# PSUM placement in the last expert phase: running row sums moved into PSUM banks, and the first-half expert scores packed to make room

A Trainium2 kernel in raw Bass, reviewed for correctness before it was run.

## The reference

~~~python
import jax, jax.numpy as jnp
from jax import lax
import numpy as np
D_MODEL = 1024
BATCH = 1
SEQ = 512
DEPTH = 1
D_MIX = D_MODEL
CONV_CH = D_MIX // 2
CONV_GROUPS = 8
CONV_K = 3
ATT_HEADS = 8
ATT_W = D_MIX - CONV_CH
HEAD_DIM = ATT_W // ATT_HEADS
Q_BLOCK = 128
PROJ_COLS = 3 * CONV_CH + 3 * ATT_W + ATT_HEADS
PEER_HEADS = 8
N_KEYS = 128
N_EXPERTS = N_KEYS * N_KEYS
PEER_TOPK = 16
D_KEY = 256
TOKEN_CHUNK = 128
EPS = 1e-6
kernel_name = "hymba_conv_fox_peer_adaln_block"
def rms_norm(x, g):
    xf = x.astype(jnp.float32)
    y = xf * lax.rsqrt(jnp.mean(xf * xf, axis=-1, keepdims=True) + EPS)
    return (y * g.astype(jnp.float32)).astype(x.dtype)
def modulate(h, shift, scale):
    return h * (1 + scale[:, None, :]) + shift[:, None, :]
def short_gated_conv(conv_b, conv_c, conv_h, conv_w):
    z = conv_c * conv_h
    kern = conv_w.reshape(CONV_K, 1, CONV_CH)
    zc = lax.conv_general_dilated(z, kern, window_strides=(1,), padding=[(CONV_K - 1, 0)],
                                  dimension_numbers=('NWC', 'WIO', 'NWC'),
                                  feature_group_count=CONV_CH)
    return conv_b * zc
def forgetting_attention(q, k, v, log_f):
    _, S_, _, hd = q.shape
    Ft = jnp.cumsum(log_f, axis=1).transpose(0, 2, 1)
    scale = hd ** -0.5
    outs = []
    for i in range(S_ // Q_BLOCK):
        st = i * Q_BLOCK
        en = st + Q_BLOCK
        logits = jnp.einsum('bqhd,bkhd->bhqk', q[:, st:en], k[:, :en]) * scale
        bias = Ft[:, :, st:en, None] - Ft[:, :, None, :en]
        mask = jnp.arange(en)[None, :] <= jnp.arange(st, en)[:, None]
        logits = jnp.where(mask, logits + bias, -jnp.inf)
        p = jax.nn.softmax(logits, axis=-1)
        outs.append(jnp.einsum('bhqk,bkhd->bqhd', p, v[:, :en]))
    return jnp.concatenate(outs, axis=1)
def peer_ffn(h, w_q, sk1, sk2, eu, ev):
    B_, S_, D = h.shape
    q = (h @ w_q).astype(jnp.float32).reshape(B_, S_, PEER_HEADS, 2, D_KEY // 2)
    s1 = jnp.einsum('bshd,nd->bshn', q[..., 0, :], sk1.astype(jnp.float32))
    s2 = jnp.einsum('bshd,nd->bshn', q[..., 1, :], sk2.astype(jnp.float32))
    v1, i1 = lax.top_k(s1, PEER_TOPK)
    v2, i2 = lax.top_k(s2, PEER_TOPK)
    cand_s = (v1[..., :, None] + v2[..., None, :]).reshape(B_, S_, PEER_HEADS, PEER_TOPK * PEER_TOPK)
    cand_i = (i1[..., :, None] * N_KEYS + i2[..., None, :]).reshape(B_, S_, PEER_HEADS, PEER_TOPK * PEER_TOPK)
    top_s, pos = lax.top_k(cand_s, PEER_TOPK)
    eidx = jnp.take_along_axis(cand_i, pos, axis=-1)
    g = jax.nn.softmax(top_s, axis=-1)
    n_chunks = (B_ * S_) // TOKEN_CHUNK
    hc = h.reshape(n_chunks, TOKEN_CHUNK, D)
    ic = eidx.reshape(n_chunks, TOKEN_CHUNK, PEER_HEADS * PEER_TOPK)
    gc = g.reshape(n_chunks, TOKEN_CHUNK, PEER_HEADS * PEER_TOPK)
    def chunk(args):
        ht, it, gt = args
        u = eu[it]
        a = jax.nn.gelu(jnp.einsum('ckd,cd->ck', u, ht).astype(jnp.float32), approximate=False) * gt
        return jnp.einsum('ck,ckd->cd', a.astype(ht.dtype), ev[it])
    out = lax.map(chunk, (hc, ic, gc))
    return out.reshape(B_, S_, D)
def setup_inputs(seed: int = 0) -> dict:
    key = jax.random.key(seed)
    ks = jax.random.split(key, 17)
    nrm = jax.random.normal
    f32 = jnp.float32
    return {
        "x": nrm(ks[0], (BATCH, SEQ, D_MODEL), f32),
        "c": nrm(ks[1], (BATCH, D_MODEL), f32),
        "w_ada": nrm(ks[2], (DEPTH, D_MODEL, 6 * D_MODEL), f32) * (0.5 * D_MODEL ** -0.5),
        "b_ada": 0.01 * nrm(ks[3], (DEPTH, 6 * D_MODEL), f32),
        "norm1_g": 1.0 + 0.02 * nrm(ks[4], (DEPTH, D_MODEL), f32),
        "w_in": nrm(ks[5], (DEPTH, D_MODEL, PROJ_COLS), f32) * D_MODEL ** -0.5,
        "b_fgate": jax.random.uniform(ks[6], (DEPTH, ATT_HEADS), f32, 1.0, 4.0),
        "conv_w": nrm(ks[7], (DEPTH, CONV_K, CONV_CH), f32) * CONV_K ** -0.5,
        "q_norm_g": 1.0 + 0.02 * nrm(ks[8], (DEPTH, HEAD_DIM), f32),
        "k_norm_g": 1.0 + 0.02 * nrm(ks[9], (DEPTH, HEAD_DIM), f32),
        "w_out": nrm(ks[10], (DEPTH, D_MIX, D_MODEL), f32) * D_MIX ** -0.5,
        "norm2_g": 1.0 + 0.02 * nrm(ks[11], (DEPTH, D_MODEL), f32),
        "w_peer_q": nrm(ks[12], (DEPTH, D_MODEL, PEER_HEADS * D_KEY), f32) * D_MODEL ** -0.5,
        "sub_keys_1": nrm(ks[13], (DEPTH, N_KEYS, D_KEY // 2), f32) * (D_KEY // 2) ** -0.5,
        "sub_keys_2": nrm(ks[14], (DEPTH, N_KEYS, D_KEY // 2), f32) * (D_KEY // 2) ** -0.5,
        "expert_u": nrm(ks[15], (DEPTH, N_EXPERTS, D_MODEL), f32) * D_MODEL ** -0.5,
        "expert_v": nrm(ks[16], (DEPTH, N_EXPERTS, D_MODEL), f32) * 0.5,
    }
def reference(x, c, w_ada, b_ada, norm1_g, w_in, b_fgate, conv_w, q_norm_g, k_norm_g,
              w_out, norm2_g, w_peer_q, sub_keys_1, sub_keys_2, expert_u, expert_v):
    B_, S_, _ = x.shape
    cuts = [CONV_CH, 2 * CONV_CH, 3 * CONV_CH, 3 * CONV_CH + ATT_W,
            3 * CONV_CH + 2 * ATT_W, 3 * CONV_CH + 3 * ATT_W]
    for l in range(DEPTH):
        mod = jax.nn.silu(c) @ w_ada[l] + b_ada[l]
        sh1, sc1, g1, sh2, sc2, g2 = jnp.split(mod, 6, axis=-1)
        h = modulate(rms_norm(x, norm1_g[l]), sh1, sc1)
        p = h @ w_in[l]
        cb, cc, ch, q, k, v, fg = jnp.split(p, cuts, axis=-1)
        y_conv = short_gated_conv(cb, cc, ch, conv_w[l])
        q = rms_norm(q.reshape(B_, S_, ATT_HEADS, HEAD_DIM), q_norm_g[l]).astype(jnp.float32)
        k = rms_norm(k.reshape(B_, S_, ATT_HEADS, HEAD_DIM), k_norm_g[l]).astype(jnp.float32)
        v = v.reshape(B_, S_, ATT_HEADS, HEAD_DIM).astype(jnp.float32)
        log_f = jax.nn.log_sigmoid((fg + b_fgate[l]).astype(jnp.float32))
        y_att = forgetting_attention(q, k, v, log_f).reshape(B_, S_, ATT_W).astype(x.dtype)
        y = jnp.concatenate([y_conv, y_att], axis=-1) @ w_out[l]
        x = x + g1[:, None, :] * y
        h2 = modulate(rms_norm(x, norm2_g[l]), sh2, sc2)
        y2 = peer_ffn(h2, w_peer_q[l], sub_keys_1[l], sub_keys_2[l], expert_u[l], expert_v[l])
        x = x + g2[:, None, :] * y2
    return x
_drawn_inputs = setup_inputs
def setup_inputs(seed=0):
    import zlib
    import numpy as np
    out = dict(_drawn_inputs(seed))
    spreads = {}
    factors = {'b_ada': 3.659,
     'norm1_g': 4.715,
     'q_norm_g': 64.0,
     'k_norm_g': 64.0,
     'norm2_g': 39.632,
     'b_fgate': 16.799}
    for name, (base, spread) in spreads.items():
        noise = np.random.default_rng([zlib.crc32(name.encode()), seed]).standard_normal(out[name].shape)
        drawn = base * np.exp(spread * noise) if base else spread * noise
        out[name] = __import__('jax').numpy.asarray(drawn.astype(out[name].dtype))
    for name, factor in factors.items():
        out[name] = (out[name] * factor).astype(out[name].dtype)
    return out
~~~

## The kernel before

This version passed the check below.

Parts that the change does not touch are left out, as marked.

~~~python
from contextlib import ExitStack
import concourse.bass as bass
from concourse import mybir
F32 = mybir.dt.float32
F32R = mybir.dt.float32r
BF16 = mybir.dt.bfloat16
U32 = mybir.dt.uint32
ALU = mybir.AluOpType
ACT = mybir.ActivationFunctionType
AX = mybir.AxisListType
P = 128
D = 1024
T = 512
DK = D // P
TT = T // P
HEADS = 8
HD = 64
CT = 4
TOPK = 16
NK = 128
PH = 8
EPS = 1e-6
LOWEST = -3.0e38
MASKED = -1.0e30
RING = 4
LINE = 1024
AREA = 107 * 1024 + 256
C_V, C_Q, C_CONV, C_OUT, C_PEER, C_U, C_E = 0, 4, 12, 24, 32, 48, 176
ADA = 48
LATE_PARTS = (2, 4, 5, 3)
HEAD_TILES = (2, 2, 4, 2, 2, 4, 2, 2)
OUT_TILES = (2, 2, 2, 2, 2, 1, 1, 0)
ADA_RING = 2
ADA_SUMMED = (7, 8)
TOK_GROUP = 8
TOK_BLOCK = 32
GROUP = 4
HALF = T // 2
PAIR = TT // 2
ROWS = 10
COEFS = 4
COEF_RING = 8
BEHIND = 5
POOL_LO = 2
PAIRED = 2
U_A2, U_T, U_B, U_C = 31, 33, 36, 100
BODY_CHUNKS = 16
BODY_GROUPS = 8
GROUPS = HALF // TOK_GROUP
BLOCKS = HALF // TOK_BLOCK
TAKE_GROUPS = 8
SCORE_RING = 3
DECAY_RING = 4
SM_C, SM_BADA, SM_G1, SM_G2, SM_CW, SM_GQ, SM_GK, SM_BF = 0, 8, 56, 64, 72, 84, 85, 86
SM_N = SM_BF + 1
def build(nc, x_t, small, w_fg, sub_keys, w_ada, w_front, out_t):
    gelu_dram = nc.dram_tensor("gelu_spill", (NK, P, HALF), F32).ap()
    decay_dram = nc.dram_tensor("decay_rows", (HEADS, T), F32).ap()
    gate_dram = nc.dram_tensor("gate_spill", (NK // GROUP, P, BLOCKS, GROUP * TOK_BLOCK), F32).ap()
    with ExitStack() as ctx:
        def sb(name, shape, dt):
            return ctx.enter_context(nc.sbuf_tensor(name, shape, dt))
        def sem(name):
            return ctx.enter_context(nc.semaphore(name))
# ... lines 65 to 136 left out
        picked = at("picked", 8, [P, 3, T], F32)
        slots = at("slots", 14, [P, 2, HALF], F32)
        gate_hi = at("gate_hi", 16, [P, HALF], F32R)
        gate_lo = at("gate_lo", 17, [P, HALF], F32R)
        cand = at("cand", 38, [P, PH, TOPK * TOPK], F32)
        cand_b = at("cand_b", 46, [P, PH, TOPK * TOPK], F32)
        hit = at("hit", 54, [P, 2, TOPK, PH * TOPK], BF16)
        slot_of = at("slot_of", 94, [P, TOPK, PH * TOPK], BF16)
        best = at("best", 99, [P, PH, TOPK], F32)
        pos = at("pos", 99.5, [P, PH * TOPK], U32)
        pos_ab = at("pos_ab", 100, [P, 2, PH * TOPK], U32)
        pos_of = at("pos_of", 101, [P, 2, PH * TOPK], BF16)
        esum = at("esum", 101.5, [P, 2, TT * PH], F32)
        gout = at("gout", 0, [P, RING, HALF], F32)
        same_key = at("same_key", 18, [P, 2, TOK_GROUP, NK], BF16)
        onehot = at("onehot", 38, [P, 2, TOK_GROUP, 3 * NK], F32R)
        gblock = at("gblock", 62, [P, 2, NK * TOK_BLOCK], F32)
        values_in = at("values_in", 62, [P, RING, D], F32)
        gates = at("gates", 78, [P, 2, BLOCKS, GROUP * TOK_BLOCK], F32)
        prod = at("prod", 4, [P, RING, HALF], F32)
        value = at("value", 22, [P, PAIRED, D], F32)
        rows = [at(f"rows{m}", (14, 18, 30, 34, 38, 42, 46, 50, 54, 58)[m], [P, D], F32) for m in range(ROWS)]
        acc = at("acc", 86, [P, PAIR, D], F32)
        coef = at("coef", 94, [P, PAIR, P], F32)
        gate_of = at("gate_of", 95, [P, PAIR, P], F32)
        expert = at("expert", 102, [P, 3, HALF], F32)
        row_at = at("row_at", 105, [P, HALF], U32)
        coef_at = at("coef_at", 106, [P, HALF], U32)
        token = sb("token", [P, PAIR], F32)
        zero = sb("zero", [P, 1], F32)
        ps = ctx.enter_context(nc.psum_tensor("ps", [P, 8, 512], F32))
        second_v = ps[:, 4, 0:PH * TOPK].rearrange("p (h b) -> p h b", b=TOPK)
        index_of = ps[:, 4, PH * TOPK:3 * PH * TOPK].rearrange("p (k a h) -> p k a h", k=2, h=PH)
        tok = ps[:, 5, 0:4 * TAKE_GROUPS * TOK_GROUP].rearrange("p (m n) -> p m n", m=4)
        raw_loaded = [sem(f"raw_loaded{s}") for s in range(RING)]
        hi_ready = sem("hi_ready")
        lo_ready = sem("lo_ready")
        chunk_used = sem("chunk_used")
        small_in = sem("small_in")
        x_in = sem("x_in")
        wfg_in = sem("wfg_in")
        keys_in = sem("keys_in")
        consts = sem("consts")
        exp_c = sem("exp_c")
        silu_ready = sem("silu_ready")
        ada1_in = [sem(f"ada1_in{k}") for k in range(2 * DK)]
        ada1_summed = sem("ada1_summed")
        ada1_done = sem("ada1_done")
        ada2_in = [sem(f"ada2_in{k}") for k in range(ADA_RING)]
        ada2_used = sem("ada2_used")
        adasum_done = sem("adasum_done")
        mod_ready = sem("mod_ready")
        sq_ready = sem("sq_ready")
        sq_summed = sem("sq_summed")
        sq_added = sem("sq_added")
        ss_ready = sem("ss_ready")
        eps_ready = sem("eps_ready")
        std_ready = sem("std_ready")
        hraw_ready = sem("hraw_ready")
        ahi_ready = sem("ahi_ready")
        hfull_ready = sem("hfull_ready")
        alo_first_ready = sem("alo_first_ready")
# ... lines 199 to 264 left out
        QK_BANKS = (0, 1, 2, 7)
# ... lines 266 to 296 left out
        def _(sp):
# ... lines 298 to 364 left out
            for c in range(C_OUT + RING + DK, C_U + 7):
                load_front(c)
            def u_step(e, q, s, again=None):
                if again is None:
                    load(C_U + 7 + e, (s + 3) % RING, C_U + 4 + e)
                elif again < 6:
                    load_again(again, again)
                sp.wait_ge(gelu_done, e + 3)
                sp.dma_start(gelu_dram[e], gout[:, s, :]).then_inc(gelu_stored[s], 16)
            def gate_store(b, buf):
                sp.wait_ge(scat_added, 8 * b + 10)
# ... lines 376 to 389 left out
            for e in range(U_C, NK):
                u_step(e, e // RING, e % RING, again=e - (NK - 7) if e >= NK - 7 else None)
                if e == U_C + 10:
# ... lines 393 to 396 left out
                    for f in range(RING):
                        values_load(f, f)
            def v_step(e, s, chunk=True, values=True, group=None):
                if chunk:
                    load_again(e + 6, s + 6)
# ... lines 402 to 420 left out
        def _(pool):
# ... lines 422 to 428 left out
            g.iota(iota_key[:, :], [[1, NK]], base=0, channel_multiplier=0,
                   allow_small_or_imprecise_dtypes=True).then_inc(consts, 1)
            g.iota(iota_slot[:, :], [[1, TOPK]], base=0, channel_multiplier=0,
                   allow_small_or_imprecise_dtypes=True).then_inc(consts, 1)
            pool.wait_ge(consts, 8)
            g.affine_select(out=ident[:, :], in_=ident[:, :], compare_op=ALU.not_equal, fill=1.0, base=0,
# ... lines 435 to 448 left out
            g.iota(token[:, :], [[P, PAIR]], base=0, channel_multiplier=1,
                   allow_small_or_imprecise_dtypes=True).then_inc(token_ready, 1)
            pool.wait_ge(token_ready, 1)
            for c in range(RING):
# ... lines 453 to 472 left out
            def fetch_row(m):
                n, t, slot = m // PAIR, m % PAIR, m % ROWS
                if m >= ROWS:
                    pool.wait_ge(row_added, m - ROWS + 1)
                g.indirect_dma_start(rows[slot][:, :], None, w_front.rearrange("c p n -> (c p) n"),
                                     bass.IndirectOffsetOnAxis(row_at[:, t * P + n:t * P + n + 1], 0))\
# ... lines 479 to 501 left out
        def _(act):
# ... lines 503 to 642 left out
            def u_step(e, q, s):
                split(None, (s + 3) % RING, q + (C_U // RING + 1 + (s >= 1)), e + C_U)
                act.wait_ge(chunk_used, e + (C_U + 1))
                act.wait_ge(gelu_stored[s], 16 * (q + 1))
                a.activation(gout[:, s, :], ps[:, 6 + s % 2, 0:HALF], ACT.Gelu).then_inc(gelu_done, 1)
            with act.Fori(0, U_A2 // RING) as i:
                for s in range(RING):
                    u_step(i * RING + s, i, s)
            def weights_exp(pair):
                act.wait_ge(topk_done, pair + 1)
                some = slice(pair * HALF, (pair + 1) * HALF)
                a.activation(picked[:, 2, some], picked[:, 2, some], ACT.Exp).then_inc(gate_exp, 1)
            for e in range(U_A2 // RING * RING, U_B):
                u_step(e, e // RING, e % RING)
                if e == U_A2:
                    weights_exp(0)
                if e == U_T + 1:
                    act.wait_ge(slots_done, 1)
                    a.activation(gate_hi[:, :], ps[:, 2, 0:HALF], ACT.Copy).then_inc(gate_hi_ready, 1)
            def take_scatter(g, s):
                for half in range(2):
# ... lines 664 to 670 left out
                            act.wait_ge(gate_stored[j // GROUP % 2], 16 * (i * (BODY_GROUPS // GROUP // 2) + (j // GROUP // 2 + 1)))
                        take_scatter(i * BODY_GROUPS + j, j)
            with act.Fori(U_C // RING, NK // RING - 1) as i:
                for s in range(RING):
                    u_step(i * RING + s, i, s)
            def again_split(e, q, s):
                act.wait_ge(raw_loaded[s], 16 * (q + (C_E // RING + 1)))
                if isinstance(e, int) and e < PAIRED:
                    act.wait_ge(chunk_used, C_E + e - RING + 1)
                else:
                    act.wait_ge(chunk_used, e + (C_E - PAIRED + 1))
                a.activation(whi[:, s % PAIRED, :], raw[:, s, :], ACT.Copy).then_inc(hi_ready, 1)
            def value_take(e, q, s):
                act.wait_ge(values_loaded[s], 16 * (q + 1))
                if not isinstance(e, int) or e >= PAIRED:
                    act.wait_ge(values_used, e - (PAIRED - 1))
                a.activation(value[:, s % PAIRED, :], values_in[:, s, :], ACT.Copy).then_inc(values_ready, 1)
            def u_last(e):
                act.wait_ge(chunk_used, e + (C_U + 1))
                act.wait_ge(gelu_stored[e % RING], 16 * (e // RING + 1))
                a.activation(gout[:, e % RING, :], ps[:, 6 + e % 2, 0:HALF], ACT.Gelu).then_inc(gelu_done, 1)
            def v_step(e, q, s, chunk=True, take=True):
                act.wait_ge(chunk_used, e + (C_E + 1))
                if not isinstance(e, int) or e >= RING:
                    act.wait_ge(prod_ready, e - (RING - 1))
                else:
                    act.wait_ge(gelu_stored[s], 16 * (NK // RING + 1))
                a.activation(gout[:, s, :], ps[:, 6 + s % 2, 0:HALF], ACT.Gelu).then_inc(gelu_done, 1)
                if chunk:
                    again_split(e + PAIRED, q + (s + PAIRED) // RING, (s + PAIRED) % RING)
                if take:
                    value_take(e + 1, q + (s + 1) // RING, (s + 1) % RING)
            u_step(NK - RING, NK // RING - 1, 0)
            for e in range(NK - RING + 1, NK):
                if e < NK - 1:
                    again_split(e - (NK - RING + 1), 0, e - (NK - RING + 1))
                u_last(e)
            value_take(0, 0, 0)
            for e in range(RING):
                v_step(e, 0, e)
                if e == 1:
                    weights_exp(1)
            with act.Fori(1, NK // RING - 1) as i:
                for s in range(RING):
                    v_step(i * RING + s, i, s)
            for e in range(NK - RING, NK):
                v_step(e, e // RING, e % RING, chunk=e + PAIRED < NK, take=e + 1 < NK)
        @block.vector
        def _(dve):
            v = nc.vector
            v.memset(eps[:, :], EPS).then_inc(eps_ready, 1)
            v.memset(zero[:, :], 0.0).then_inc(zero_ready, 1)
            dve.wait_ge(exp_c, 1)
            v.tensor_scalar_add(silu[:, 1, :], silu[:, 0, :], 1.0)
            dve.drain()
            v.reciprocal(silu[:, 2, :], silu[:, 1, :])
            v.tensor_scalar(gqs[:, :], sm[:, SM_GQ:SM_GQ + 1], float(HD) ** -0.5, None, ALU.mult)
            dve.drain()
            v.tensor_tensor(silu[:, 0, :], sm[:, SM_C:SM_C + DK], silu[:, 2, :], ALU.mult).then_inc(silu_ready, 1)
            def add_square(k):
                dve.wait_ge(sq_ready, DK + k + 1)
                if k == 0:
                    v.tensor_copy(sqsum[:, :], sq2[:, 0, :]).then_inc(sq_added, 1)
                else:
                    dve.drain()
                    v.tensor_tensor(sqsum[:, :], sqsum[:, :], sq2[:, k % 2, :], ALU.add).then_inc(sq_added, 1)
            def norm_reciprocal(n):
                dve.wait_ge(std_ready, n + 1)
                v.reciprocal((rstd, rstd2)[n][:, :], (std[:, 0, :], std2[:, :])[n])
            def make_hraw(n, k):
# ... lines 741 to 744 left out
                v.scalar_tensor_tensor((hraw, hraw2)[n][:, k % 2, :], xt[:, k, :], gs[:, n, k:k + 1],
                                       (rstd, rstd2)[n][:, :],
                                       ALU.mult, ALU.mult).then_inc(hraw_ready, 1)
            def make_alo(n, k, part):
                dve.wait_ge(ahi_ready, n * DK + k + 1)
                v.scalar_tensor_tensor(alo[:, k, :], (hraw, hraw2)[n][:, k % 2, :], sh(part, k),
                                       ahi[:, k, :].bitcast(F32),
                                       ALU.add, ALU.subtract).then_inc(alo_ready, 1)
            def modulated(n, part, first, beyond):
                for k in range(first, beyond + 1):
                    if k < beyond:
                        make_hraw(n, k)
                    if k > first and (n, k - 1) >= (0, DK // 2):
                        make_alo(n, k - 1, part)
            def ada_term(total, k, tile, ready):
                if k == 0:
                    ins = v.tensor_scalar(total, tile, silu[:, 0, 0:1], None, ALU.mult)
                else:
                    ins = v.scalar_tensor_tensor(total, tile, silu[:, 0, k:k + 1], total, ALU.mult, ALU.add)
                if ready is not None:
                    ins.then_inc(ready, 1)
            def take_mod(n, done, bank=7):
                first = LATE_PARTS[n] * DK
                dve.wait_ge(adasum_done, done)
                v.tensor_tensor(mod[:, first:first + DK], ps[:, bank, first:first + DK],
                                sm[:, SM_BADA + first:SM_BADA + first + DK], ALU.add).then_inc(mod_ready, 1)
            def first_ada(half, k):
                dve.wait_ge(ada1_in[half * DK + k], 16)
# ... lines 773 to 775 left out
            def first_mod(half):
# ... lines 777 to 779 left out
                v.tensor_tensor(columns(mod[:, 0:2 * DK]), columns(ps[:, 7, 0:2 * DK]),
                                columns(sm[:, SM_BADA:SM_BADA + 2 * DK]), ALU.add).then_inc(mod_ready, 1)
                dve.drain()
                k0 = half * DK // 2
# ... lines 784 to 818 left out
            def head_normed(i):
# ... lines 820 to 823 left out
                if i >= CT:
                    v.scalar_tensor_tensor(kn[:, i % CT, :], ps[:, QK_BANKS[i % 4], :], sm[:, SM_GK:SM_GK + 1], rstd[:, :],
                                           ALU.mult, ALU.mult).then_inc(qk_ready, 1)
                    return
                for b in range(2):
# ... lines 829 to 837 left out
            def conv_part(n):
                i = n // 3
                if n % 3 == 1:
                    dve.wait_ge(cgate_ready, i + 1)
                    dve.wait_ge(chunk_used, C_CONV + n + 1)
                    v.tensor_tensor(zbuf[:, 2:T + 2], ps[:, conv_bank(n), :], cgate[:, :], ALU.mult).then_inc(z_ready, 1)
                    dve.drain()
                    w = [sm[:, SM_CW + 3 * i + k:SM_CW + 3 * i + k + 1] for k in range(3)]
# ... lines 846 to 850 left out
                elif n % 3 == 2:
                    dve.wait_ge(chunk_used, C_CONV + n + 1)
                    v.tensor_tensor(yconv[:, :], ps[:, conv_bank(n), :], taps[:, :], ALU.mult).then_inc(yconv_ready, 1)
            def conv_lo(n):
                i = n // 3
# ... lines 856 to 871 left out
            for h in range(HEADS + 1):
                b = h % 2
                if h < HEADS:
# ... lines 875 to 883 left out
                    dve.drain()
                    v.tensor_scalar(stat[:, b, 1, :], stat[:, b, 0, :], -1.0, None, ALU.mult).then_inc(max_ready, 1)
                if h >= 3 and h % 2 == 1:
                    heads_lo(h // 2 - 1)
# ... lines 888 to 941 left out
            v.tensor_copy(slot_of[:, :, :], iota_slot[:, :].unsqueeze(2).to_broadcast([P, TOPK, PH * TOPK]))
            def pick_experts(t, last=False):
                values = top_v[:, t, :, :].rearrange("p (h s) a -> p h s a", s=2)
                v.tensor_copy(second_v, values[:, :, 1, :])
# ... lines 946 to 1003 left out
            for k in range(2):
                v.tensor_copy(slots[:, k, :], ps[:, k, 0:HALF]).then_inc(slots_taken, 1)
            dve.wait_ge(gate_hi_ready, 1)
            v.tensor_tensor(gate_lo[:, :], ps[:, 2, 0:HALF], gate_hi[:, :].bitcast(F32), ALU.subtract)\
# ... lines 1008 to 1017 left out
            def make_onehots(g, s):
                dve.wait_ge(scat_done, g * 2 + 2)
                wide = [P, TOK_GROUP, NK]
                tokens = slice(s * TOK_GROUP, (s + 1) * TOK_GROUP)
                first, second, hi, lo = (tok[:, m, tokens].unsqueeze(2).to_broadcast(wide) for m in range(4))
                key = iota_key[:, :].unsqueeze(1).to_broadcast(wide)
                same, o = same_key[:, s % 2, :, :], onehot[:, s % 2, :, :]
                v.tensor_tensor(same, key, first, ALU.is_equal)
                v.tensor_tensor(o[:, :, 0:NK], key, second, ALU.is_equal)
                dve.drain()
                v.tensor_tensor(o[:, :, NK:2 * NK], same, hi, ALU.mult)
                v.tensor_tensor(o[:, :, 2 * NK:3 * NK], same, lo, ALU.mult).then_inc(onehot_ready, 1)
            def add_lo(g, s):
                for half in range(2):
                    dve.wait_ge(scat_hi_taken, g * 2 + (half + 1))
                    v.tensor_tensor(group_gates(s, half), group_gates(s, half), group_sums(1, half), ALU.add)\
                     .then_inc(scat_added, 1)
            def scatter_steps(i, final=False):
                for s in range(TAKE_GROUPS):
                    if s + 1 < TAKE_GROUPS:
# ... lines 1038 to 1045 left out
            with dve.Fori(0, takes - 1) as i:
                scatter_steps(i)
            scatter_steps(takes - 1, final=True)
            dve.wait_ge(scat_done, 4 + 2 * GROUPS)
            pick_experts(2)
            pick_experts(3, last=True)
            fetched = [picked[:, k, HALF:T] for k in range(3)]
            dve.wait_ge(token_ready, 1)
            v.scalar_tensor_tensor(expert[:, 0, :], fetched[0], float(NK), fetched[1], ALU.mult, ALU.add)
            dve.drain()
            v.tensor_scalar(expert[:, 1, :], expert[:, 0, :], float(C_E * P), None, ALU.add)
            for t in range(PAIR):
                some = slice(t * P, (t + 1) * P)
                v.tensor_scalar(expert[:, 2, some], expert[:, 0, some], float(HALF), token[:, t:t + 1], ALU.mult, ALU.add)
            dve.drain()
            v.tensor_copy(row_at[:, :], expert[:, 1, :])
            v.tensor_copy(coef_at[:, :], expert[:, 2, :]).then_inc(places_ready, 1)
            def make_prod(e):
                g, s = e // GROUP, e % GROUP
                dve.wait_ge(gelu_done, NK + 3 + e)
                if s == 0:
                    dve.wait_ge(gate_in[g % 2], 16 * (g // 2 + 1))
                if e >= PAIRED:
                    dve.wait_ge(values_used, e - PAIRED + 1)
                v.tensor_tensor(prod[:, e % PAIRED, :].rearrange("p (b t) -> p b t", t=TOK_BLOCK),
                                gout[:, e % RING, :].rearrange("p (b t) -> p b t", t=TOK_BLOCK),
                                gates[:, g % 2, :, s * TOK_BLOCK:(s + 1) * TOK_BLOCK], ALU.mult).then_inc(prod_ready, 1)
            def again_lo(e):
                dve.wait_ge(hi_ready, C_E + e + 1)
                v.tensor_tensor(wlo[:, e % PAIRED, :], raw[:, e % RING, :], whi[:, e % PAIRED, :].bitcast(F32),
                                ALU.subtract).then_inc(u_lo_ready, 1)
            def scale_coefs(b):
                dve.wait_ge(coef_in[b % COEF_RING], 16 * PAIR * COEFS * (b // COEF_RING + 1))
                some = slice(b * COEFS, (b + 1) * COEFS)
                v.tensor_tensor(coef[:, :, some], coef[:, :, some], gate_of[:, :, some], ALU.mult)
                dve.drain()
            def add_rows(n):
                if n % COEFS == 0:
                    scale_coefs(n // COEFS)
                for t in range(PAIR):
                    m = n * PAIR + t
                    dve.wait_ge(row_in[m % ROWS], 16 * (m // ROWS + 1))
                    row, factor = rows[m % ROWS][:, :], coef[:, t, n:n + 1]
                    if n == 0:
                        v.tensor_scalar(acc[:, t, :], row, factor, None, ALU.mult).then_inc(row_added, 1)
                    else:
                        v.scalar_tensor_tensor(acc[:, t, :], row, factor, acc[:, t, :], ALU.mult, ALU.add)\
                         .then_inc(row_added, 1)
            def rows_done(e):
                return max(0, e - BEHIND) * NK // (NK - BEHIND)
            for e in range(NK):
                make_prod(e)
                if e + PAIRED < NK:
                    again_lo(e + PAIRED)
                if e == 3:
                    weights_normed(1)
                    dve.drain()
                    v.tensor_copy(gate_of[:, :, :].rearrange("p t n -> p (t n)"), fetched[2])
                    dve.drain()
                for n in range(rows_done(e), rows_done(e + 1)):
                    dve.drain()
                    add_rows(n)
            for j in range(DK):
                dve.wait_ge(out_done, j // 2 + 1)
                for f in range(2):
                    total = ps[:, 4 * f + j // 2, j % 2 * HALF:(j % 2 + 1) * HALF]
                    x_j = xt[:, j, f * HALF:(f + 1) * HALF]
                    v.scalar_tensor_tensor(x_j, total, sh(5, j), x_j, ALU.mult, ALU.add).then_inc(out_ready, 1)
        @block.tensor
        def _(pe):
            mm = nc.tensor.matmul
            pe.sem_inc(scat_done, 4)
            def column(k):
                return slice(k * P, (k + 1) * P)
            def product(out, pairs):
                for n, ((shi, slo), (mhi, mlo)) in enumerate(pairs):
                    mm(out, shi, mhi, start=n == 0, stop=False)
                    mm(out, shi, mlo, start=False, stop=False)
                    last = mm(out, slo, mhi, start=False, stop=n == len(pairs) - 1)
                return last
            def weights(slot, k):
                return whi[:, slot, column(k)], wlo[:, slot, column(k)]
            def project(c, out, hi, lo):
                pe.wait_ge(lo_ready, c + 1)
                product(out, [(weights(c % RING, k), (hi[:, k, :], lo[:, k, :])) for k in range(DK)])\
                    .then_inc(chunk_used, 1)
            def project_as_ready(chunks, outs, hi, lo, waits):
                for n, (k, hi_wait, lo_wait) in enumerate(waits):
                    def lo_product(c, out):
                        last = mm(out, weights(c % RING, k)[0], lo[:, k, :], start=False, stop=n == DK - 1)
                        if n == DK - 1:
                            last.then_inc(chunk_used, 1)
                    pe.wait_ge(*(lo_wait if n else hi_wait))
                    for c, out in zip(chunks, outs):
                        if n == 0:
                            pe.wait_ge(lo_ready, c + 1)
                        wh, wl = weights(c % RING, k)
                        mm(out, wh, hi[:, k, :], start=n == 0, stop=False)
                        mm(out, wl, hi[:, k, :], start=False, stop=False)
                        if n:
                            lo_product(c, out)
                    if n == 0:
                        pe.wait_ge(*lo_wait)
                        for c, out in zip(chunks, outs):
                            lo_product(c, out)
            def modulation(total, first, bank=7):
                for k in range(total.shape[-1] // P):
                    n = first + k
                    last = mm(ps[:, bank, n:n + 1], total[:, column(k)], ones[:, 0:1], start=True, stop=True)
                return last
            def late_modulation(n, total=adasum2, bank=7):
                pe.wait_ge(ada2_used, (n + 1) * DK)
                modulation(total, LATE_PARTS[n] * DK, bank).then_inc(adasum_done, 1)
            def first_modulation(half):
                rest = range(ADA_SUMMED[half], DK)
# ... lines 1161 to 1199 left out
            def head_squares(i):
                pe.wait_ge(qsq_lo_ready, i + 1)
                out = ps[:, 3 + i % 2, :]
                mm(out, head_ones_r[:, :], qsq_hi[:, i % 2, :], start=True, stop=False)
                mm(out, head_ones_r[:, :], qsq_lo[:, i % 2, :], start=False, stop=True).then_inc(qss_ready, 1)
            for i in range(2 * CT):
                if i < 3:
# ... lines 1207 to 1275 left out
                    pe.wait_ge(x_updated, j - 1)
                project(C_OUT + j, ps[:, j % 2, :], yhi, ylo)
            pe.wait_ge(mod_ready, 4)
            late_modulation(3, total=adasum3)
            pe.wait_ge(sq_added, DK - 1)
            mm(ps[:, 2, :], ones[:, :], sqsum[:, :], start=True, stop=False)
            pe.wait_ge(sq_ready, 2 * DK)
            mm(ps[:, 2, :], ones[:, :], sq2[:, (DK - 1) % 2, :], start=False, stop=True).then_inc(ss_ready, 1)
            late_modulation(2, bank=6)
            def key_scores(c):
                pe.wait_ge(pq_taken, c + 1)
                if c >= 2:
                    pe.wait_ge(scores_taken, c - 1)
                for t in range(TT):
                    last = mm(ps[:, 2 + c % 2, column(t)], pq[:, c % 2, column(t)], keys[:, c % 2, :],
                              start=True, stop=True)
                last.then_inc(scores_done, 1)
            pe.wait_ge(keys_in, 16)
            project_as_ready([C_PEER, C_PEER + 1], [ps[:, 0, :], ps[:, 1, :]], ahi, alo,
                             [(k, (ahi_ready, DK + k + 1), lo_parts(1, k)) for k in range(DK)])
            key_scores(0)
            for c in range(2, 2 * PH):
                pe.wait_ge(pq_taken, c - 1)
                project(C_PEER + c, ps[:, c % 2, :], ahi, alo)
                key_scores(c - 1)
            key_scores(2 * PH - 1)
            pe.wait_ge(mod_ready, 6)
            def u_tile(e, s, tokens=slice(HALF, T), again=False):
                pe.wait_ge(gelu_done, e + 1)
                if again and (not isinstance(e, int) or e >= NK + POOL_LO):
                    pe.wait_ge(u_lo_ready, e - (NK + POOL_LO - 1))
                else:
                    pe.wait_ge(lo_ready, e + (C_U + 1))
                product(ps[:, 6 + s % 2, 0:HALF],
                        [(weights(s % RING, k), (ahi[:, k, tokens], alo[:, k, tokens])) for k in range(DK)])\
                    .then_inc(chunk_used, 1)
            def scatter(g, s):
                pe.wait_ge(onehot_ready, g + 1)
                for k in range(TOK_GROUP):
                    o = onehot[:, s % 2, k, :]
                    if k % 4 == 0:
                        pe.wait_ge(scat_added, g * 2 + (k // 4 + 1))
                    last = mm(ps[:, k // 2, k % 2 * 2 * NK:(k % 2 + 1) * 2 * NK], o[:, 0:NK], o[:, NK:3 * NK],
                              start=True, stop=True)
                    if k % 4 == 3:
                        last.then_inc(scat_done, 1)
            with pe.Fori(0, U_A2 // RING) as i:
                for s in range(RING):
                    u_tile(i * RING + s, s)
            for e in range(U_A2 // RING * RING, U_B):
                u_tile(e, e)
                if e == U_T:
                    pe.wait_ge(gates_ready, 1)
                    for k in range(3):
                        for t in range(PAIR):
                            last = nc.tensor.transpose(ps[:, k, column(t)], picked[:, k, column(t)], ident[:, :])
                    last.then_inc(slots_done, 1)
            pe.wait_ge(slots_taken, 3)
            with pe.Fori(0, (U_C - U_B) // BODY_CHUNKS) as i:
                for m in range(BODY_CHUNKS):
                    u_tile(i * BODY_CHUNKS + (U_B + m), m)
                    for j in groups_after(m):
                        scatter(i * BODY_GROUPS + j, j)
            with pe.Fori(U_C // RING, NK // RING) as i:
                for s in range(RING):
                    u_tile(i * RING + s, s)
            def v_tile(e, s, final=False):
                pe.wait_ge(prod_ready, e + 1)
                pe.wait_ge(values_ready, e + 1)
                slot = s % PAIRED
                for j in range(DK):
                    last = mm(ps[:, j // 2, j % 2 * HALF:(j % 2 + 1) * HALF], value[:, slot, column(j)],
                              prod[:, slot, :], start=False, stop=final, skip_group_check=True)
                    if final and j % 2 == 1:
                        if j == 1:
                            pe.wait_ge(row_added, PAIR * NK)
                            pe.wait_ge(gelu_done, 2 + 2 * NK)
                        for i in (j - 1, j):
                            for t in range(PAIR):
                                at_i = slice(i % 2 * HALF + t * P, i % 2 * HALF + (t + 1) * P)
                                turned = nc.tensor.transpose(ps[:, 4 + j // 2, at_i], acc[:, t, column(i)], ident[:, :])
                        turned.then_inc(out_done, 1)
                if not final:
                    last.then_inc(values_used, 1)
            def again(e, s):
                u_tile(e + NK, s % PAIRED, tokens=slice(0, HALF), again=True)
            pe.wait_ge(zero_ready, 1)
            pe.wait_ge(scat_added, 2 + 2 * GROUPS)
            for b in range(DK // 2):
                mm(ps[:, b, 0:1], ident[:, :], zero[:, :], start=True, stop=True)
            for e in range(PAIRED):
                again(e, e)
            with pe.Fori(0, NK // PAIRED - 1) as i:
                for s in range(PAIRED):
                    v_tile(i * PAIRED + s, s)
                    again(i * PAIRED + (s + PAIRED), s)
            for e in range(NK - PAIRED, NK):
                v_tile(e, e, final=e == NK - 1)
def kernel(x, c, w_ada, b_ada, norm1_g, w_in, b_fgate, conv_w, q_norm_g, k_norm_g,
           w_out, norm2_g, w_peer_q, sub_keys_1, sub_keys_2, expert_u, expert_v):
    import numpy as np
    import concourse.bacc as bacc
    from concourse.bass_utils import run_bass_kernel_spmd
    def tiles(w):
        n = w.shape[1] // P
        return w.reshape(DK, P, n, P).transpose(2, 1, 0, 3).reshape(n, P, D)
    def features(w):
        return w.reshape(-1, P).T
    half = CT * P
    w_in = w_in[0]
    parts = [w_in[:, i * half:(i + 1) * half] for i in range(6)]
    gate_b, gate_c, gate_h = (tiles(w) for w in parts[:3])
    conv = np.stack([gate_c, gate_h, gate_b], axis=1).reshape(3 * CT, P, D)
    values = parts[5].reshape(CT, 2, P, half).transpose(0, 2, 1, 3).reshape(CT, P, D)
    u = expert_u[0].reshape(NK, P, DK, P).transpose(0, 3, 2, 1).reshape(NK, P, D)
    stream = np.concatenate([values, tiles(parts[3]), tiles(parts[4]), conv, tiles(w_out[0]),
                             tiles(w_peer_q[0]), u, expert_v[0].reshape(NK, P, D)])
    small = np.concatenate([
        features(c[0]), features(b_ada[0]), features(norm1_g[0]), features(norm2_g[0]),
        conv_w[0].reshape(3, CT, P).transpose(2, 1, 0).reshape(P, 3 * CT),
        np.tile(q_norm_g[0], P // HD)[:, None], np.tile(k_norm_g[0], P // HD)[:, None],
        np.pad(b_fgate[0], (0, P - HEADS))[:, None]], axis=1)
    arrays = {
        "x_t": x[0].T.reshape(DK, P, T).transpose(1, 0, 2),
# ... lines 1400 to 1405 left out
    arrays = {n: np.ascontiguousarray(a) for n, a in arrays.items()}
    nc = bacc.Bacc("TRN2", target_bir_lowering=False, num_devices=1)
    aps = [nc.dram_tensor(n, a.shape, F32, kind="ExternalInput").ap() for n, a in arrays.items()]
    out_t = nc.dram_tensor("out_t", (D, T), F32, kind="ExternalOutput").ap()
    build(nc, *aps, out_t)
    r = run_bass_kernel_spmd(nc, [arrays], core_ids=[0])
    return np.ascontiguousarray(r.results[0]["out_t"].T).reshape(1, T, D)
~~~

## The change

The change keeps most of the running sum of gathered expert rows in PSUM: token tile 0 in banks 4 and 5, and the first half of token tile 1 in bank 7. For the parts kept in PSUM, the Vector engine's multiply-adds then take only one large SBUF operand and leave the SBUF interface shared with GpSimd free for the row gathers. The last row step writes the finished sums into `acc`, where the closing transposes read them. To free bank 7, the two alternating score tiles of the second pass over the experts become the two halves of bank 6, through `u_again`.

~~~diff
--- before.py
+++ after.py
@@ -167,8 +167,12 @@
         ps = ctx.enter_context(nc.psum_tensor("ps", [P, 8, 512], F32))
         second_v = ps[:, 4, 0:PH * TOPK].rearrange("p (h b) -> p h b", b=TOPK)
         index_of = ps[:, 4, PH * TOPK:3 * PH * TOPK].rearrange("p (k a h) -> p k a h", k=2, h=PH)
         tok = ps[:, 5, 0:4 * TAKE_GROUPS * TOK_GROUP].rearrange("p (m n) -> p m n", m=4)
+        BANK = D // 2
+        sums = [ps[:, 4:6, :].rearrange("p b n -> p (b n)"), ps[:, 7, :]]
+        def u_again(s):
+            return ps[:, 6, s % PAIRED * HALF:(s % PAIRED + 1) * HALF]
         raw_loaded = [sem(f"raw_loaded{s}") for s in range(RING)]
         hi_ready = sem("hi_ready")
         lo_ready = sem("lo_ready")
         chunk_used = sem("chunk_used")
@@ -694,9 +698,9 @@
                 if not isinstance(e, int) or e >= RING:
                     act.wait_ge(prod_ready, e - (RING - 1))
                 else:
                     act.wait_ge(gelu_stored[s], 16 * (NK // RING + 1))
-                a.activation(gout[:, s, :], ps[:, 6 + s % 2, 0:HALF], ACT.Gelu).then_inc(gelu_done, 1)
+                a.activation(gout[:, s, :], u_again(s), ACT.Gelu).then_inc(gelu_done, 1)
                 if chunk:
                     again_split(e + PAIRED, q + (s + PAIRED) // RING, (s + PAIRED) % RING)
                 if take:
                     value_take(e + 1, q + (s + 1) // RING, (s + 1) % RING)
@@ -1085,13 +1089,17 @@
                 for t in range(PAIR):
                     m = n * PAIR + t
                     dve.wait_ge(row_in[m % ROWS], 16 * (m // ROWS + 1))
                     row, factor = rows[m % ROWS][:, :], coef[:, t, n:n + 1]
-                    if n == 0:
-                        v.tensor_scalar(acc[:, t, :], row, factor, None, ALU.mult).then_inc(row_added, 1)
-                    else:
-                        v.scalar_tensor_tensor(acc[:, t, :], row, factor, acc[:, t, :], ALU.mult, ALU.add)\
-                         .then_inc(row_added, 1)
+                    parts = [(slice(0, D), sums[0])] if t == 0 else \
+                        [(slice(BANK, D), acc[:, 1, BANK:D]), (slice(0, BANK), sums[1])]
+                    for some, so_far in parts:
+                        total = acc[:, t, some] if n == NK - 1 else so_far
+                        if n == 0:
+                            last = v.tensor_scalar(total, row[:, some], factor, None, ALU.mult)
+                        else:
+                            last = v.scalar_tensor_tensor(total, row[:, some], factor, so_far, ALU.mult, ALU.add)
+                    last.then_inc(row_added, 1)
             def rows_done(e):
                 return max(0, e - BEHIND) * NK // (NK - BEHIND)
             for e in range(NK):
                 make_prod(e)
@@ -1299,15 +1307,15 @@
                 project(C_PEER + c, ps[:, c % 2, :], ahi, alo)
                 key_scores(c - 1)
             key_scores(2 * PH - 1)
             pe.wait_ge(mod_ready, 6)
-            def u_tile(e, s, tokens=slice(HALF, T), again=False):
+            def u_tile(e, s, tokens=slice(HALF, T), out=None, again=False):
                 pe.wait_ge(gelu_done, e + 1)
                 if again and (not isinstance(e, int) or e >= NK + POOL_LO):
                     pe.wait_ge(u_lo_ready, e - (NK + POOL_LO - 1))
                 else:
                     pe.wait_ge(lo_ready, e + (C_U + 1))
-                product(ps[:, 6 + s % 2, 0:HALF],
+                product(ps[:, 6 + s % 2, 0:HALF] if out is None else out,
                         [(weights(s % RING, k), (ahi[:, k, tokens], alo[:, k, tokens])) for k in range(DK)])\
                     .then_inc(chunk_used, 1)
             def scatter(g, s):
                 pe.wait_ge(onehot_ready, g + 1)
@@ -1357,9 +1365,9 @@
                         turned.then_inc(out_done, 1)
                 if not final:
                     last.then_inc(values_used, 1)
             def again(e, s):
-                u_tile(e + NK, s % PAIRED, tokens=slice(0, HALF), again=True)
+                u_tile(e + NK, s % PAIRED, tokens=slice(0, HALF), out=u_again(s), again=True)
             pe.wait_ge(zero_ready, 1)
             pe.wait_ge(scat_added, 2 + 2 * GROUPS)
             for b in range(DK // 2):
                 mm(ps[:, b, 0:1], ident[:, :], zero[:, :], start=True, stop=True)
~~~

## The check

The check is the build for the chip, then a run in the instruction-level simulator with its race detector on. The run must end, and the outputs must be finite and agree with the reference within bounds. The ways it can end:

A. it passes
B. a data race: two accesses to the same memory (SBUF, PSUM or DRAM) that nothing orders, a PSUM bank conflict among them
C. a semaphore race: a wait that different increments can meet, or an increment or clear that is not ordered with a wait and can change what the wait sees
D. deadlock or hang: instructions wait on each other for ever, whether the build finds the cycle, the simulator stops, or the run times out
E. NaN or inf turns up in an output or on the way
F. wrong values: finite, but they differ from the reference by more than the check allows
G. a read of memory that was never written or still holds another tile's data, or an access out of bounds
H. the build refuses the kernel: no space, an operand or instruction that the hardware rules do not allow, or a check of the builder such as low-precision accumulation
I. the chip stops the program with an error

## The review, before the run

**Row sums, first write.** `rows_done` gives n = 0 at e = 5 (1·128//123 = 1). By then `make_prod(5)` has waited for `gelu_done` ≥ NK+8.
- Bank 7 was last read by the Gelu of expert 127, which brings `gelu_done` to NK+2, so that read is over. `again` no longer writes bank 7.
- Banks 4 and 5 held `second_v`, `index_of` and `tok`. In the lines shown the Vector engine uses them, and those uses come earlier in its order.
- `v_tile` stays in banks 0 to 3 until the end.

**Row sums, trips.** Each `add_rows(n)` follows `dve.drain()`, so the read-modify-write of `sums[0]`, `sums[1]` and `acc[:, 1, BANK:D]` is separated from the previous trip. The parts within one trip are disjoint. At n = NK-1 the result goes to `acc[:, t, some]`, so all of `acc` is written before it is read.

**Counts.** `row_added` still rises once per (n, t), on the last instruction of the pair, for a total of PAIR·NK = 256. That matches `pe.wait_ge(row_added, PAIR * NK)`. The older `make_onehots` relies on the same in-order completion with a single increment. `fetch_row` reuse of `rows` is unaffected.

**Closing transposes into banks 4 to 7.** They come after all of `row_added` and after `gelu_done` ≥ 2+2·NK, so both the sums and bank 6 are free.

**Operand rules.** `scalar_tensor_tensor` has one PSUM tensor input, fp32 output and 1024 contiguous columns. The scalar is in SBUF. No obvious build refusal.

**Accumulation flags.** Each `product` opens with `start=True`, which clears the written-bits of all of bank 6. The group in the other half is already complete in PE order and its data is kept, so values should hold.

**Bank 6: the place that deserves the least trust.** `u_again` returns `ps[:, 6, s % PAIRED * HALF:...]`, so consecutive experts share one bank and differ only in columns. Before, `ps[:, 6 + s % 2, 0:HALF]` put them in two banks. The waits were not changed.

`u_tile` waits `pe.wait_ge(gelu_done, e + 1)`. The store's `sp.wait_ge(gelu_done, e + 3)` shows that the Gelu of expert e brings the count to e+3. The wait therefore covers only the Gelu of e-2. That protects the same half, not the neighbouring one.

At the start of the phase:
- `again(0)` writes columns 0:256 and raises `chunk_used`.
- ACT's `v_step(0)` waits `chunk_used` ≥ C_E+1, then reads `u_again(0)` and raises `gelu_done` to 131.
- `again(1)` is next on PE and waits `gelu_done` ≥ NK+2 = 130, which the Gelu of expert 127 already meets. Its weights come from `again_split(1)`, which ACT issued before `u_last`.

PE can therefore run its 24 matmuls into columns 256:512 of bank 6 while ACT reads columns 0:256. Nothing orders the two.

In steady state PE runs `again(e+1)`, `v_tile(e)`, `again(e+2)`. `v_tile(e)` waits `prod_ready` ≥ e+1, which proves the Gelu of e but not of e+1. The wait on `u_lo_ready` leads back to `again_split(e+2)`, which ACT issues before the Gelu of e+1. `values_ready` leads back to `value_take(e)`, earlier still. So `again(e+2)` is unordered with the Gelu of e+1 on the same bank.

The Trainium skill's page "PSUM — Partial Sum Buffer" says a TensorE write and a ScalarE read in one bank and quadrant collide even at disjoint columns, so the semaphores must guard by bank. The older code follows that rule: `pe.wait_ge(mod_ready, 4)` precedes `late_modulation(3, ...)`, which writes other columns of bank 7, and the next modulation goes to bank 6. The race detector should report bank 6.

**Deadlock.** No wait value changed and no new wait was added, so the semaphore graph is as before.

**Numerics.** The products and their summation order are the same, in fp32.

Chances: A 6%, B 87%, C 1%, D 1%, E 1%, F 1%, G 1%, H 2%, I 0%.

Forecast: B

## The result

The version failed with a data race.

~~~text
PsumBankConflict: PSUM bank conflict (core 0): Activation READ(ps) and the earlier PE WRITE(ps) both use PSUM bank 6, partitions 0-31, and nothing orders them: the earlier instruction is PE instruction #4880 and engine Activation is only synchronized with PE instructions through #4860. Two engines may not access one 2048-byte PSUM bank within the same 32-partition quadrant at the same time, reads included and whether or not their bytes overlap (here partitions 0-127 on PE and 0-127 on Activation): the bank is one single-ported RAM per partition and the hardware does not arbitrate. On trn2 the NEFF runs to completion and NRT reports TRAINIUM_NC_ERROR_TYPE_PSUM_COLLISION (NRT_EXEC_COMPLETED_WITH_ERR, code 1004), a colliding read can return corrupted data and a colliding Activation or DVE write is mostly dropped; measured for every pairing of a PE write, an Activation read or write and a DVE read or write in one block, clean across quadrants and across banks. Order the two with a semaphore wait, or put them on different banks. (neuron-cc's scheduler fences such pairs, in a pass concourse does not run; Tile serializes the accesses to each PSUM bank.)
Prior Instruction I-10187 :  PE Matmult out=[dt.float32@ps_set+3328:[[4096, 128], [1, 256]]] in=[dt.float32r@alo_set+3072:[[4096, 128], [1, 256]], dt.float32r@whi_set+1792:[[4096, 128], [1, 128]]] start_tensor_calc=False stop_tensor_calc=False tile_size=(128, 128) tile_position=(0, 0) 
Current Instruction I-4026 : ACT Activation wait:S[gelu_stored0]>=528 out=[dt.float32@gout_119_set:[[1024, 128], [1, 256]]] in=[dt.float32@ps_set+3072:[[4096, 128], [1, 256]], 0, 1, 0] func=ActivationFunctionType.Gelu  update:S[gelu_done]++1
~~~

## The repair

A later version passed the same check. Against the failing version:

~~~diff
--- before.py
+++ after.py
@@ -164,20 +164,19 @@
         coef_at = at("coef_at", 106, [P, HALF], U32)
         token = sb("token", [P, PAIR], F32)
         zero = sb("zero", [P, 1], F32)
         ps = ctx.enter_context(nc.psum_tensor("ps", [P, 8, 512], F32))
         second_v = ps[:, 4, 0:PH * TOPK].rearrange("p (h b) -> p h b", b=TOPK)
         index_of = ps[:, 4, PH * TOPK:3 * PH * TOPK].rearrange("p (k a h) -> p k a h", k=2, h=PH)
         tok = ps[:, 5, 0:4 * TAKE_GROUPS * TOK_GROUP].rearrange("p (m n) -> p m n", m=4)
         BANK = D // 2
         sums = [ps[:, 4:6, :].rearrange("p b n -> p (b n)"), ps[:, 7, :]]
-        def u_again(s):
-            return ps[:, 6, s % PAIRED * HALF:(s % PAIRED + 1) * HALF]
+        u_again = ps[:, 6, 0:HALF]
         raw_loaded = [sem(f"raw_loaded{s}") for s in range(RING)]
         hi_ready = sem("hi_ready")
         lo_ready = sem("lo_ready")
         chunk_used = sem("chunk_used")
         small_in = sem("small_in")
         x_in = sem("x_in")
         wfg_in = sem("wfg_in")
         keys_in = sem("keys_in")
         consts = sem("consts")
@@ -693,19 +692,19 @@
                 act.wait_ge(chunk_used, e + (C_U + 1))
                 act.wait_ge(gelu_stored[e % RING], 16 * (e // RING + 1))
                 a.activation(gout[:, e % RING, :], ps[:, 6 + e % 2, 0:HALF], ACT.Gelu).then_inc(gelu_done, 1)
             def v_step(e, q, s, chunk=True, take=True):
                 act.wait_ge(chunk_used, e + (C_E + 1))
                 if not isinstance(e, int) or e >= RING:
                     act.wait_ge(prod_ready, e - (RING - 1))
                 else:
                     act.wait_ge(gelu_stored[s], 16 * (NK // RING + 1))
-                a.activation(gout[:, s, :], u_again(s), ACT.Gelu).then_inc(gelu_done, 1)
+                a.activation(gout[:, s, :], u_again, ACT.Gelu).then_inc(gelu_done, 1)
                 if chunk:
                     again_split(e + PAIRED, q + (s + PAIRED) // RING, (s + PAIRED) % RING)
                 if take:
                     value_take(e + 1, q + (s + 1) // RING, (s + 1) % RING)
             u_step(NK - RING, NK // RING - 1, 0)
             for e in range(NK - RING + 1, NK):
                 if e < NK - 1:
                     again_split(e - (NK - RING + 1), 0, e - (NK - RING + 1))
                 u_last(e)
@@ -1303,19 +1302,19 @@
                              [(k, (ahi_ready, DK + k + 1), lo_parts(1, k)) for k in range(DK)])
             key_scores(0)
             for c in range(2, 2 * PH):
                 pe.wait_ge(pq_taken, c - 1)
                 project(C_PEER + c, ps[:, c % 2, :], ahi, alo)
                 key_scores(c - 1)
             key_scores(2 * PH - 1)
             pe.wait_ge(mod_ready, 6)
             def u_tile(e, s, tokens=slice(HALF, T), out=None, again=False):
-                pe.wait_ge(gelu_done, e + 1)
+                pe.wait_ge(gelu_done, e + (2 if again and (not isinstance(e, int) or e > NK) else 1))
                 if again and (not isinstance(e, int) or e >= NK + POOL_LO):
                     pe.wait_ge(u_lo_ready, e - (NK + POOL_LO - 1))
                 else:
                     pe.wait_ge(lo_ready, e + (C_U + 1))
                 product(ps[:, 6 + s % 2, 0:HALF] if out is None else out,
                         [(weights(s % RING, k), (ahi[:, k, tokens], alo[:, k, tokens])) for k in range(DK)])\
                     .then_inc(chunk_used, 1)
             def scatter(g, s):
                 pe.wait_ge(onehot_ready, g + 1)
@@ -1360,19 +1359,19 @@
                             pe.wait_ge(gelu_done, 2 + 2 * NK)
                         for i in (j - 1, j):
                             for t in range(PAIR):
                                 at_i = slice(i % 2 * HALF + t * P, i % 2 * HALF + (t + 1) * P)
                                 turned = nc.tensor.transpose(ps[:, 4 + j // 2, at_i], acc[:, t, column(i)], ident[:, :])
                         turned.then_inc(out_done, 1)
                 if not final:
                     last.then_inc(values_used, 1)
             def again(e, s):
-                u_tile(e + NK, s % PAIRED, tokens=slice(0, HALF), out=u_again(s), again=True)
+                u_tile(e + NK, s % PAIRED, tokens=slice(0, HALF), out=u_again, again=True)
             pe.wait_ge(zero_ready, 1)
             pe.wait_ge(scat_added, 2 + 2 * GROUPS)
             for b in range(DK // 2):
                 mm(ps[:, b, 0:1], ident[:, :], zero[:, :], start=True, stop=True)
             for e in range(PAIRED):
                 again(e, e)
             with pe.Fori(0, NK // PAIRED - 1) as i:
                 for s in range(PAIRED):
                     v_tile(i * PAIRED + s, s)
~~~

## Which parts matter

Each of these was run through the same check:

- only the part of the repair at lines 1312 to 1312 (from `pe.wait_ge(gelu_done, e + 1)`) of the failing version: passed the check

## Why

The fault lies in two places that do not fit together. `u_again` now returns `ps[:, 6, s % PAIRED * HALF:(s % PAIRED + 1) * HALF]`, so successive experts of the second pass use the two halves of one bank. The wait in `u_tile`, `pe.wait_ge(gelu_done, e + 1)`, is unchanged from the time when they alternated between banks 6 and 7.

The Gelu of expert e brings `gelu_done` to e+3, as `sp.wait_ge(gelu_done, e + 3)` shows. Waiting for e+1 therefore proves the Gelu of e-2. With two banks that was enough, because e-2 was the last reader of the bank about to be written. With one bank, the last reader is the Gelu of e-1.

The tool's message can be counted out:
- The Activation waits for `gelu_stored0` at 528 = 16 · 33, which is `16 * (NK // RING + 1)` with s = 0. It is the Gelu in `v_step(0)`, reading offset 3072, columns 0:256 of bank 6.
- The PE write is at 3328 = 3072 + 256, the other half. Its `whi` offset 1792 is 1024 + 6 · 128: slot 1, k = 6. Its `alo` offset 3072 is 6 · 512, again k = 6. It is the second matmul of k = 6 in `again(1)`, the 20th of its 24.
- #4860 is 20 earlier than #4880. That fits the last matmul of `again(0)`, the one that raises `chunk_used`.

The order of events is as follows. `again(0)` finishes and releases the Gelu of `v_step(0)`. PE goes on to `again(1)`, which needs `gelu_done` ≥ 130. The Gelu of expert 127 has already supplied that. The Activation engine knows of PE only through `again(0)`, and `again(1)` does not wait for the read.

By the code, the loop has the same gap. `again(e+2)` waits for the Gelu of e and not for that of e+1. The message reports one pair, the first; none from the loop is shown.

The repair's changed wait removes the fault. For `again` with e above NK it waits for `gelu_done` ≥ e+2, the Gelu of e-1. `again(1)` then waits for 131, which only the Gelu of `v_step(0)` gives. In the other direction, `act.wait_ge(chunk_used, e + (C_E + 1))` already held the read behind its own product. Writes and reads of bank 6 now strictly alternate.

`again(0)` can keep e+1 = 129. That proves the Gelu of expert 126, the last reader of bank 6, while expert 127 is read from bank 7.

This is a cure and not a silencing, since a real semaphore edge was added. The run of that line alone passed, with the two halves still in use.

The rest of the repair, `u_again = ps[:, 6, 0:HALF]` and its two uses, has nothing to do with the race. Once tiles alternate strictly, a second half gains nothing. The single tile without the new wait was not run; by the code it would leave the same conflict and let PE overwrite scores not yet read.

The evidence does not settle what the lost overlap costs in time, nor whether the failing version's numbers would have been right.

## On a chip

It would do harm on a chip whenever the two accesses overlap in time. The Trainium skill's page "PSUM — Partial Sum Buffer" reports that a TensorE write and a ScalarE read in one bank and quadrant collide even at disjoint columns: the run ends with status 1004 and the colliding read mostly returns wrong data. The tool's message names the same status and says that a colliding read can return corrupted data; no chip run of this kernel is shown.

## The review in hindsight

The review was right in letter, bank and instruction pair. The deciding step was to turn the wait into an expert number: it used `sp.wait_ge(gelu_done, e + 3)` to find that `gelu_done` ≥ e+1 covers "only the Gelu of e-2", and then set that against the new placement, where the neighbouring tile shares the bank. It then named the first place where this bites, `again(1)` beside the Gelu of `v_step(0)`, with the threshold 130 already met by expert 127. The tool reported that pair.

It also tested the other waits that could have supplied the order by accident (`prod_ready`, `u_lo_ready`, `values_ready`) and traced each back to an ACT instruction issued before the Gelu in question. No real flaw shows in the argument. The loop race it derived agrees with the code, but no run reported it separately.

## What to carry to other kernels

When tiles that alternated between PSUM banks are packed into one bank, work out again every wait that guarded the alternation. A threshold that proves the reader two tiles back is done protects the same columns but not the neighbouring ones, and a TensorE write conflicts with a ScalarE read anywhere in the same bank and quadrant. Translate each threshold into the tile it proves finished, and compare that with the last reader of the whole bank. Two halves of one bank cannot serve as a double buffer that TensorE and another engine use at the same time in the same 32-partition quadrant.
